# A change to a kernel

A Trainium2 kernel in raw Bass. Each change is traced through the code before it is run; then its result is given, and at the end why.

## The inputs

From the reference program:

~~~python
D_MODEL = 1024
BATCH = 1
SEQ = 256
DEPTH = 4
N_MIXERS = 3
GRID_W = 64
D_FF = 2816
NORM_EPS = 1e-6
HG_HEADS = 8
HG_DK = D_MODEL // HG_HEADS
HG_DV = D_MODEL // HG_HEADS
HG_CHUNK = 16
NA_HEADS = 16
NA_HEAD_DIM = D_MODEL // NA_HEADS
NA_WIN_R = 8
NA_WIN_C = 16
MLA_HEADS = 16
MLA_Q_LORA = 768
MLA_KV_LORA = 256
MLA_NOPE = 64
MLA_ROPE = 32
MLA_V = 64
ROPE_THETA = 10000.0
Q_BLOCK = 128
N_A = (DEPTH + 2) // 3
N_B = (DEPTH + 1) // 3
N_C = DEPTH // 3
NEG_INF = -1e30
DEPTH_2 = 2
HEAD_DIM = 64
CONV_CH = 256
CONV_K = 31
SC_CH = 256
SC_K = 3
SWA_Q_HEADS = 4
SWA_KV_HEADS = 2
WINDOW = 128
BLOCK = 128
FOX_HEADS = 4
N_BUCKETS = 32
MAX_DISTANCE = 128
N_BRANCH = 4
EPS = 1e-6
NEG_INF_2 = -1e30
SWA_COLS = (SWA_Q_HEADS + 2 * SWA_KV_HEADS) * HEAD_DIM
FOX_COLS = 3 * FOX_HEADS * HEAD_DIM + FOX_HEADS
SPLITS = tuple(int(s) for s in np.cumsum(_SIZES)[:-1])
IN_COLS = int(sum(_SIZES))
_drawn_inputs = setup_inputs
def setup_inputs(seed=0):
    out = dict(first_inputs(seed))
    for name, value in second_inputs(seed + 1).items():
        if name != "x":
            out[name + "_2"] = value
    return out
def setup_inputs(seed=0):
    import zlib
    import numpy as np
    out = dict(_drawn_inputs(seed))
    spreads = {}
    factors = {'na_q_norm': 8.0,
     'na_k_norm': 8.0,
     'mla_q_a_norm': 8.0,
     'mla_kv_a_norm': 8.0,
     'mla_q_norm': 8.0,
     'mla_k_norm': 8.0,
     'conf_dw_b_2': 4.549,
     'conf_ln_g_2': 45.752,
     'conf_ln_b_2': 113.125,
     'swa_q_norm_2': 50.442,
     'swa_k_norm_2': 56.626,
     'swa_sink_2': 200.0,
     'fox_q_norm_2': 54.164,
     'fox_k_norm_2': 58.955,
     'ffn2_norm_2': 12.257,
     'rel_bias_2': 49.096,
     'ffn1_norm_2': 8.0,
     'b_forget_2': 28.056,
     'mix_norm_2': 2.68}
    for name, (base, spread) in spreads.items():
        noise = np.random.default_rng([zlib.crc32(name.encode()), seed]).standard_normal(out[name].shape)
        drawn = base * np.exp(spread * noise) if base else spread * noise
        out[name] = __import__('jax').numpy.asarray(drawn.astype(out[name].dtype))
    for name, factor in factors.items():
        out[name] = (out[name] * factor).astype(out[name].dtype)
    return out
~~~

## The kernel

This version passes the check below. Parts that the changes do not touch are left out, as marked.

~~~python
from contextlib import ExitStack
import numpy as np
import concourse.bass as bass
from concourse import mybir
F32 = mybir.dt.float32
F32R = mybir.dt.float32r
BF16 = mybir.dt.bfloat16
U8 = mybir.dt.uint8
ACT = mybir.ActivationFunctionType
ALU = mybir.AluOpType
AX_X = mybir.AxisListType.X
P = 128
T = 256
# ... lines 14 to 67 left out
PARAMS = {}
def _params():
    at = 0
    for name, width in (
        [(f"norm{l}_{s}", KC) for l in range(LAYERS_1 + LAYERS_2) for s in range(3)]
# ... lines 73 to 83 left out
CONSTS = {}
# ... lines 85 to 103 left out
def build(nc, W, PRM, CST, START, RPB, XIN, OUT, TOE_ROWS, TOE):
    ctx = ExitStack()
    with ctx:
        def sb(name, shape, dt=F32):
            return ctx.enter_context(nc.sbuf_tensor(name, shape, dt))
        def sem(name):
            return ctx.enter_context(nc.semaphore(name))
# ... lines 111 to 136 left out
        zero16 = sb("zero16", [1, 4 * P], BF16)
# ... lines 138 to 140 left out
        prod = [ctx.enter_context(nc.psum_tensor(f"prod{i}", [P, 2, T], F32)) for i in range(2)]
        stat = [ctx.enter_context(nc.psum_tensor(f"stat{i}", [P, 2, T], F32)) for i in range(2)]
# ... lines 143 to 202 left out
        pv_done = sem("pv_done")
        ot_high = sem("ot_high")
# ... lines 205 to 209 left out
        def par(name, i=0, n=1, p=P):
            a, _ = PARAMS[name]
# ... lines 212 to 283 left out
        def _(sp):
# ... lines 285 to 328 left out
        def _(pe):
# ... lines 330 to 343 left out
            def bank():
# ... lines 345 to 348 left out
                return prod[n % 2]
            def stat_bank():
# ... lines 351 to 354 left out
                return stat[n % 2]
            def zero(out):
                nc.tensor.matmul(out[:, :, :], zero16[:, 0:P], zero16[:, 0:2 * T], start=True, stop=True, skip_group_check=True)
            def chunks(out, s, rhs, n_chunks=2, k_chunks=KC, first=0, wait=None):
                if wait is not None:
                    zero(out)
                    for k in range(k_chunks):
                        pe.wait_ge(wait, c.up(wait))
                        for n in range(n_chunks):
                            last = three(out[:, n, :], tile_of(s, first + n * k_chunks + k), rhs(k), False, True,
                                         skip_group_check=True)
# ... lines 366 to 422 left out
            def project_tokens(s, n_slabs, cols, k_per_slab):
                out = [bank() for _ in range(TT)]
# ... lines 425 to 429 left out
                        for tt in range(TT):
                            tok = slice(tt * P, (tt + 1) * P)
                            w = (high[:, (s + j) % HIGH, i * cols:(i + 1) * cols], low[:, (s + j) % LOW, i * cols:(i + 1) * cols])
                            last = three(out[tt][:, :, :].rearrange("p a t -> p (a t)")[:, 0:cols],
                                         (xh[:, kk, tok], xl[:, kk, tok]), w, kk == 0, kk == KC - 1)
                    last.then_inc(slab_done, 1)
                    k += len(ks)
            def value_part(out, s, part):
                slab_in(s)
                for i in range(4):
                    k = 4 * part + i
                    for tt, tok in enumerate(slice(t * P, (t + 1) * P) for t in range(TT)):
                        w = (high[:, s % HIGH, i * 2 * T:(i + 1) * 2 * T], low[:, s % LOW, i * 2 * T:(i + 1) * 2 * T])
                        last = three(out[tt][:, :, :].rearrange("p a t -> p (a t)"), (xh[:, k, tok], xl[:, k, tok]), w,
                                     k == 0, k == KC - 1)
                last.then_inc(slab_done, 1)
            def ffn(s0, low_early):
                def gate(out, s):
                    return chunks(out, s, operand)
                def down(s, f, final=False):
                    for n in range(KC):
                        for k in range(2):
                            last = three(acc[n // 2][:, n % 2, :], tile_of(s, 2 * n + k),
                                         (hidh[:, f % 2, k, :], hidl[:, f % 2, k, :]), False, True, skip_group_check=True)
                        if final and n % 2 and n < KC - 1:
                            last.then_inc(pair_done, 1)
                    return last
                base, hids = n_prod[0], c.now(hid_ready)
                assert base % 2 == 0
                opening(s0, low_early)
                if s0 == 0:
                    pe.wait_ge(toe_rows_done, 1)
                for bank_of_sums in acc:
                    zero(bank_of_sums)
                with pe.Fori(0, (FI - 1) // 2) as i:
                    for u in range(2):
                        s = s0 + 2 + 3 * u
                        pe.wait_ge(low_ready, i * TURN + (s + 1))
                        pe.wait_ge(evac, i * 4 + (base + 2 * u + 1))
                        gate(prod[0], s).then_inc(slab_done, 1)
                        pe.wait_ge(low_ready, i * TURN + (s + 2))
                        pe.wait_ge(evac, i * 4 + (base + 2 * u + 2))
                        gate(prod[1], s + 1).then_inc(slab_done, 1)
                        pe.wait_ge(low_ready, i * TURN + (s + 3))
                        pe.wait_ge(hid_ready, i * 2 + (hids + u + 1))
                        down(s + 2, u).then_inc(slab_done, 1)
                n_prod[0] += 2 * (FI - 1)
                slab_in(s0 + FFN_SLABS - 1)
                pe.wait_ge(hid_ready, c.up(hid_ready, FI))
                down(s0 + FFN_SLABS - 1, FI - 1, final=True).then_inc(slab_done, 1)
            def out_projection(s):
                for j in range(4):
                    project(s + j, mixed)
            def attention(kind, heads, scores, values):
                probs, probsT = buffers[kind]
                pairs = heads // 2
                pe.wait_ge(evac, n_prod[0])
                exps = c.now(exp_done)
                c.up(exp_done, heads)
                for i in range(pairs + 3):
                    if i < pairs:
                        if i >= 2:
                            pe.wait_ge(exp_done, exps + 2 * (i - 1))
                        terms = len(scores(2 * i, 0))
                        for tt in range(TT):
                            for n in range(terms):
                                for u in range(2):
                                    lhs, rhs = scores(2 * i + u, tt)[n]
                                    last = nc.tensor.matmul(acc[2 * (i % 2) + u][:, tt, :], lhs, rhs, start=(n == 0),
                                                            stop=(n == terms - 1))
                                    if tt == TT - 1 and n == terms - 1:
                                        last.then_inc(s_done, 1)
                    if i >= 3:
                        pair = i - 3
                        if pair >= 2:
                            pe.wait_ge(ot_ready, ot_base + pair - 1)
                        pe.wait_ge(pt_ready, c.up(pt_ready, 2))
                        for kt in range(TT):
                            for u in range(2):
                                last = nc.tensor.matmul(stat[pair % 2][half64(u), 0, :], values(2 * pair + u, kt), probsT[u][:, kt, :],
# ... lines 510 to 515 stand in the diff
                                for tt in range(TT):
                                    last = nc.tensor.transpose(prod[u][:, kt, tt * P:(tt + 1) * P],
                                                               probs[(2 * (i - 2) + u) % 4][:, tt, kt * P:(kt + 1) * P], ident)
                            last.then_inc(t_done, 1)
            def hg(s):
                opening(s, False)
                for j in range(2, 7):
                    project(s + j)
                b_grown, b_taken, b_copied, b_out = (c.now(x) for x in (tree_ready, tree_taken, copied, mix_taken))
                def sums(name):
                    n = TREE_STEP[name]
                    if n >= 2:
                        kind, g = TREE_STEPS[n - 2]
                        if (kind, g) in COPIES:
                            pe.wait_ge(copied, b_copied + COPIES[kind, g])
                        elif kind == "out":
                            pe.wait_ge(mix_taken, b_out + g + 1)
                        else:
                            pe.wait_ge(tree_taken, b_taken + 7 * g + kind + 1)
                    return acc[2 * (n % 2):2 * (n % 2) + 2]
                def heads_of(g):
                    return [(h, h - g * GROUP) for h in range(g * GROUP, (g + 1) * GROUP)]
                def toks():
                    return [slice(tt * P, (tt + 1) * P) for tt in range(TT)]
                def own_tokens(g):
                    pe.wait_ge(tree_ready, b_grown + GROWN["own", g])
                    out = sums(("own", g))
                    for h, i in heads_of(g):
                        for tok in toks():
                            last = nc.tensor.matmul(out[i // 2][:, i % 2, tok], hg_ks[:, h, tok], hg_q[:, h, tok], start=True, stop=True)
                    last.then_inc(tree_done, 1)
                def level(n, g):
                    half = HALVES[n]
                    if n:
                        pe.wait_ge(keys_ready, c.up(keys_ready))
                    out = sums((n, g))
                    for h, i in heads_of(g):
                        for tok in toks():
                            o = out[i // 2][:, i % 2, tok]
                            if n:
                                last = nc.tensor.matmul(o, hg_km[:, h, tok], sides(hg_qy[:, h, tok], half), start=True, stop=True)
                                continue
                            o4 = o.rearrange("p (b two l) -> p b two l", two=2, l=half)
                            for keys, queries, side in ((hg_kg, hg_qf, 1), (hg_kx, hg_qy, 0)):
                                q4 = queries[:, h, tok].rearrange("p (b two l) -> p b two l", two=2, l=half)
                                last = nc.tensor.matmul(o4[:, :, side, :], keys[:, h, tok], q4[:, :, side, :],
                                                        start=True, stop=True, skip_group_check=True)
                    last.then_inc(tree_done, 1)
                def across(g):
                    lo, hi = toks()
                    pe.wait_ge(tree_ready, b_grown + GROWN[6, g])
                    out = sums(("across", g))
                    for h, i in heads_of(g):
                        nc.tensor.matmul(out[i // 2][:, i % 2, hi], hg_kg[:, h, lo], hg_qf[:, h, hi], start=True, stop=True)
                        last = nc.tensor.matmul(out[i // 2][:, i % 2, lo], hg_kx[:, h, hi], hg_qy[:, h, lo], start=True, stop=True)
                    last.then_inc(tree_done, 1)
                def outputs(g):
                    out = sums(("out", g))
                    for h, i in heads_of(g):
                        for tt, tok in enumerate(toks()):
                            o = out[i // 2][:, i % 2, tok]
                            nc.tensor.matmul(o, hg_v[:, tt, h * P:(h + 1) * P], hg_ad[:, h, tok], start=True, stop=False)
                            last = nc.tensor.matmul(o, hg_v[:, 1 - tt, h * P:(h + 1) * P], hg_ao[:, h, tok], start=False, stop=True)
                    last.then_inc(tree_done, 1)
                def output_sums(g):
                    b = stat_bank()
                    for j in range(2):
                        pe.wait_ge(sq_ready, c.up(sq_ready))
                        for i in range(2):
                            at = 2 * j + i
                            last = nc.tensor.matmul(b[0:32, 0, :], con("whole", 6 - 2 * at, 32), hg_sq[:, GROUP * g + at, :],
                                                    start=(at == 0), stop=(at == 3))
                    last.then_inc(stat_done, 1)
                    return (n_stat[0] - 1) % 2
                def output_spread(q):
                    pe.wait_ge(root_ready, c.up(root_ready))
                    for j in range(2):
                        b = bank()
                        spread(q, [(2 * j + i, b[:, i, :]) for i in range(2)])
                own_tokens(0)
# ... lines 596 to 600 left out
                out = [bank() for _ in range(TT)]
# ... lines 602 to 607 left out
                out = [bank() for _ in range(TT)]
# ... lines 609 to 639 left out
            def spread(q, chunks_out):
                for chunk, out in chunks_out:
                    g, at = chunk // 4, chunk % 4
                    a, _ = CONSTS["spread"]
# ... lines 644 to 650 left out
            def na(s):
# ... lines 652 to 666 left out
                out = [bank() for _ in range(TT)]
# ... lines 668 to 671 left out
                out = [bank() for _ in range(TT)]
# ... lines 673 to 742 left out
            def branches(s):
# ... lines 744 to 778 left out
                def outputs(i):
# ... lines 780 to 782 left out
                    for kt in range(TT):
                        for u in range(2):
                            last = nc.tensor.matmul(stat[i % 2][half64(u), 0, :], br_values(2 * i + u, kt), probsT[u][:, kt, :],
# ... lines 786 to 859 left out
        def _(act):
# ... lines 861 to 933 left out
            def attention(heads, kind):
# ... lines 935 to 937 left out
                for i in range(pairs + 3):
                    for u in range(2):
                        h = 2 * i + u
                        if 2 <= i < pairs + 2:
                            act.wait_ge(t_done, c.up(t_done))
                            nc.scalar.activation(probsT[u], prod[u][:, :, :], ACT.Copy).then_inc(pt_ready, 1)
# ... lines 944 to 950 left out
                    if i >= 3:
                        act.wait_ge(pv_done, c.up(pv_done))
                        nc.scalar.activation(oh[:, i - 3, :], stat[(i - 3) % 2][:, 0, :], ACT.Copy).then_inc(ot_high, 1)
# ... lines 954 to 1084 left out
            def branches(s, gain, l):
# ... lines 1086 to 1124 left out
                def output_high(i):
                    act.wait_ge(pv_done, c.up(pv_done))
                    nc.scalar.activation(oh[:, i, :], stat[i % 2][:, 0, :], ACT.Copy).then_inc(ot_high, 1)
# ... lines 1128 to 1216 left out
        def _(dve):
# ... lines 1218 to 1227 left out
            def product(s=None):
# ... lines 1229 to 1234 left out
                return prod[n % 2]
# ... lines 1236 to 1250 left out
            def variance(width, n, factor=1.0, rows=P):
# ... lines 1252 to 1254 left out
                v.tensor_scalar(var[0:rows, q, 0:width], stat[q][0:rows, :, :].rearrange("p a t -> p (a t)")[:, 0:width],
# ... lines 1256 to 1302 left out
            def columns():
# ... lines 1304 to 1306 left out
                own(v.tensor_copy(rstdT[:, :], stat[q][:, 0, 0:TT]), var_ready)
# ... lines 1308 to 1325 left out
            def ffn(s0, gain, low_early, between=None):
# ... lines 1327 to 1350 left out
                with dve.Fori(0, (FI - 1) // 2) as i:
                    for u in range(2):
# ... lines 1353 to 1356 left out
                        v.tensor_tensor(gs[:, :, :], prod[0][:, :, :], over(rstd[:, :], 2), ALU.mult).then_inc(evac, 1)
# ... lines 1358 to 1364 left out
                        v.tensor_tensor(hid[:, :, :], prod[1][:, :, :], sg[:, :, :], ALU.mult).then_inc(evac, 1)
# ... lines 1366 to 1391 left out
            def attention(heads, kind, scale=None, bias=None):
                probs, _ = buffers[kind]
# ... lines 1394 to 1420 left out
            def low_out(pair):
                dve.wait_ge(ot_high, c.up(ot_high))
                v.tensor_tensor(ol[:, pair, :], stat[pair % 2][:, 0, :], oh[:, pair, :].bitcast(F32), ALU.subtract).then_inc(ot_ready, 1)
# ... lines 1424 to 1428 left out
            def hg(s, which, gain):
# ... lines 1430 to 1503 left out
                def normed_outputs(g):
                    for i in range(2):
# ... lines 1506 to 1508 left out
                        y = prod[n_prod[0] % 2]
# ... lines 1510 to 1580 left out
            def mla(s, gain):
# ... lines 1582 to 1608 left out
                def rotation(src, dst, n):
                    dve.wait_ge(rot_done, c.up(rot_done))
                    b = prod[n_prod[0] % 2]
# ... lines 1612 to 1644 left out
            def branches(s, l, gain):
# ... lines 1646 to 1673 left out
                probs, _ = buffers["branches"]
# ... lines 1675 to 1797 left out
                for i in range(2):
                    last = v.scalar_tensor_tensor(br_conv[:, i, :], stat[q][:, 0, :], -1.0 / (2 * P), br_conv[:, i, :], ALU.mult, ALU.add)
# ... lines 1800 to 1826 left out
            own(v.memset(zero16[:, :], 0.0), zeros_ready)
# ... lines 1828 to 1874 left out
        def _(pool):
# ... lines 1876 to 1993 left out
def layout(z):
# ... lines 1995 to 2003 left out
    for layer, (s1, sm, s2) in enumerate(STAGES):
        l2 = layer - LAYERS_1
        if l2 < 0:
            for i, name in enumerate(("ffn1_norm", "mix_norm", "ffn2_norm")):
                put(f"norm{layer}_{i}", by_chunk(z[name][layer]))
# ... lines 2009 to 2011 left out
        else:
            for i, name in enumerate(("ffn1_norm_2", "mix_norm_2", "ffn2_norm_2")):
                put(f"norm{layer}_{i}", by_chunk(z[name][l2]))
# ... lines 2015 to 2112 left out
~~~

## The check

Each version is built for the chip and then run in the instruction-level simulator with its race detector on. The run must end, and the outputs must be finite and agree with the reference within bounds. A version can fail by a data race, a semaphore race, a deadlock, NaN or inf, wrong values, a read of memory that it has not written, or a refusal by the build. The simulator fills memory that was never written with NaN and refuses most reads of bytes that still belong to an earlier tile.

## Change 1, to the kernel above

~~~diff
--- before.py
+++ after.py
@@ -510,6 +510,8 @@
                                                         start=(kt == 0), stop=(kt == TT - 1))
                         last.then_inc(pv_done, 1)
                     if 2 <= i < pairs + 2:
+                        for _ in range(8):
+                            nc.tensor.matmul(stat[i % 2][:, 1, :], zero16[:, 0:P], zero16[:, 0:T], start=True, stop=True, skip_group_check=True)
                         for u in range(2):
                             pe.wait_ge(p_ready, c.up(p_ready))
                             for kt in range(TT):
~~~

### Trace

1. The diff has one hunk, in the TensorE `attention` loop, at the top of `if 2 <= i < pairs + 2:`. It adds eight matmuls per trip that write `stat[i % 2][:, 1, :]` with `start=True, stop=True, skip_group_check=True`, reading `zero16[:, 0:P]` and `zero16[:, 0:T]`. No semaphore is waited on or incremented.

2. Operands. `zero16` is `[1, 512]` bf16 in SBUF. `lhsT` is `[1, 128]` and `rhs` is `[1, 256]`, so K = 1, M = 128, N = 256. The output is `[128, 256]` fp32 in PSUM, within 512 columns. All slices are in bounds and legal for TensorE. `zero16` is written by `own(v.memset(zero16[:, :], 0.0), zeros_ready)`. The TensorE wait on `zeros_ready` is among the lines left out.

3. Banks. `stat[i]` is `[P, 2, T]` fp32: 2 × 256 × 4 = 2048 bytes per partition, the size of one bank. The allocation addresses are not printed. If each tensor starts on a bank, `[:, 0, :]` (bytes 0 to 1023) and `[:, 1, :]` (bytes 1024 to 2047) share one bank. The new write covers 128 partitions, so all four quadrants.

4. Users of `stat` in trip i. TensorE writes `stat[pair % 2][half64(u), 0, :]` with `pair = i - 3`, then `last.then_inc(pv_done, 1)`. ScalarE reads `stat[(i - 3) % 2][:, 0, :]` after `act.wait_ge(pv_done, ...)` and increments `ot_high`. VectorE's `low_out(pair)` waits on `ot_high`, reads `stat[pair % 2][:, 0, :]` and increments `ot_ready`.

5. Parity. For 16 heads `pairs` = 8, and the new matmuls run for i = 2 to 9.
- i = 2: no value matmul; new writes to `stat[0]`.
- i = 3: pair 0 into `stat[0]`; new writes to `stat[1]`.
- i = 4: pair 1 into `stat[1]`; new writes to `stat[0]`.
- i = 5: pair 2 into `stat[0]`; new writes to `stat[1]`.
- i = 9: pair 6 into `stat[0]`; new writes to `stat[1]`.
- i = 10: pair 7; no new writes.

Since i − 3 and i have opposite parity, the new writes avoid the bank just filled. They go to the bank of pair i − 4, filled one trip earlier.

6. Do the new `start=True` matmuls break an accumulation group? The group over `kt` opens and closes inside one trip, before the new matmuls. The Trainium skill, in "PSUM — Partial Sum Buffer", states that matmuls start and complete in program order and that the first-matmul flag clears written-bits over the bank, not data. Pair i − 4's columns keep their values, and the next group in that bank begins with `start=(kt == 0)`. The sums stay intact.

7. Are the readers of pair i − 4 finished when the new writes land? The only guard is `if pair >= 2: pe.wait_ge(ot_ready, ot_base + pair - 1)`. Taking one `ot_ready` increment per pair, as `low_out` shows, the value `ot_base + pair - 1` covers pairs 0 to pair − 2.
- i = 4: pair = 1, no wait. The new writes hit `stat[0]`, read by ScalarE and VectorE for pair 0.
- i = 5: the wait is `ot_base + 1`, covering pair 0. The new writes hit `stat[1]`, being read for pair 1.
- i = 9: the wait is `ot_base + 5`, covering pairs 0 to 4. The new writes hit pair 5's bank.

The guard falls one pair short on each of these trips.

8. Does another wait order the ScalarE read? In trip i TensorE waits `pt_ready` for `c.up(pt_ready, 2)`. At i = 3 that is the first two increments, made in ScalarE's trip 2; at i = 4 it is ScalarE's trip 3 copies. In ScalarE's trip 3 those copies stand before the `if i >= 3:` read of `stat[0]`, so they say nothing about that read. The `exp_done` wait at i = 4 is `exps + 6`, heads 0 to 5. The place of the exponentials in ScalarE's trip is left out (lines 944 to 950), and it precedes the `stat` read within a trip.

9. Does another wait order the VectorE read? `low_out(0)` follows ScalarE's read through `ot_high`. The TensorE waits on VectorE work that could cover it are `ot_ready` and possibly `p_ready`. The new matmuls stand before this trip's `pe.wait_ge(p_ready, ...)`. The previous trip's `p_ready` wait comes before that trip's transposes, which feed `t_done`, then ScalarE's trip 3 copies, then the `stat[0]` read, then `low_out(0)`. It was therefore met before `low_out(0)` could start. No printed wait places `low_out(0)` ahead of the writes at i = 4.

10. Does the disjoint column range save it? The bytes differ: writes at 1024 to 2047, reads at 0 to 1023. The same PSUM page reports that two engines on one bank and quadrant collide even on disjoint columns, and that guarding goes by bank, not address. The TensorE writes and the two reads share bank and quadrants without order.

11. The first writes, at i = 2 and 3, meet earlier users of `stat` such as `variance`. Their ordering lies in lines left out. Semaphore counts are unchanged, so no deadlock or semaphore race arises, and space does not grow.

12. Weighing. The missing order between the new writes and the reads of pair i − 4 holds on every schedule from i = 4 of the first `attention` call. Values are otherwise unaffected. A pass needs the detector to compare addresses only. The forecast is a PSUM bank conflict reported as a data race.

Verdict before the run: it fails with a data race (chance of passing: 14 in 100).

### Result

The version failed with a data race.

~~~text
PsumBankConflict: PSUM bank conflict (core 0): PE WRITE(stat0) and the earlier Activation READ(stat0) both use PSUM bank 6, partitions 0-31, and nothing orders them: the earlier instruction is Activation instruction #345 and engine PE is only synchronized with Activation instructions through #342.
Prior Instruction I-15568 : ACT Activation wait:S[pv_done]>=1 out=[dt.float32r@ends_set:[[4096, 128], [1, 256]]] in=[dt.float32@stat0_set:[[512, 128], [1, 256]], 0, 1, 0] func=ActivationFunctionType.Copy  update:S[ot_high]++1
Current Instruction I-3733 :  PE Matmult out=[dt.float32@stat0_set+256:[[512, 128], [1, 256]]] in=[dt.bfloat16@zero16_set:[[512, 1], [1, 256]], dt.bfloat16@zero16_set:[[512, 1], [1, 128]]] start_tensor_calc=True stop_tensor_calc=True tile_size=(32, 128) tile_position=(0, 0) 
~~~

## Trying a fix

Steps 7 and 8 found this fault. I-15568 is ScalarE's `oh` copy for pair 0 (`pv_done`>=1, instruction #345); I-3733 is an added matmul on `stat0`+256 at i = 4. Both use bank 6, partitions 0-31, while TensorE is synchronized only through #342.

~~~diff
--- before.py
+++ after.py
@@ -512,5 +512,5 @@
                     if 2 <= i < pairs + 2:
                         for _ in range(8):
-                            nc.tensor.matmul(stat[i % 2][:, 1, :], zero16[:, 0:P], zero16[:, 0:T], start=True, stop=True, skip_group_check=True)
+                            nc.tensor.matmul(prod[i % 2][:, 1, :], zero16[:, 0:P], zero16[:, 0:T], start=True, stop=True, skip_group_check=True)
                         for u in range(2):
                             pe.wait_ge(p_ready, c.up(p_ready))
~~~

From i = 3 the `pt_ready` wait above the added matmuls covers both ScalarE copies out of `prod` from the previous trip. At i = 2 the `evac` wait at the start of `attention` likely covers all earlier readers. The transposes then overwrite the zeros in queue order before `t_done`. All eight matmuls stay, and no count or space changes. The remaining risk is an earlier `prod` reader in a left-out line that `evac` does not count. Chance of passing: 93 in 100.

The patched version passed the check.

The passing run bears out the cause and the move from `stat` to `prod`; the patched version was not run on a chip. The patch cures the fault: the eight matmuls keep their place and number, no wait is added, and `stat` is left to its own users. It gives up no part of the change. That `evac` covers the earlier `prod` readers at i = 2 was guessed from left-out lines; the run reported no conflict there.

## Why change 1 failed

The deciding rule comes from the Trainium skill, "PSUM — Partial Sum Buffer": two engines on one bank and quadrant collide even on disjoint columns. In the kernel before the change, the next write to `stat[0]` after pair 0's is pair 2's, at i = 5, behind the wait for `ot_base + 1`.

On a chip, that page measures error 1004 and wrong read data when such accesses overlap in time; not run.

The trace in hindsight. Steps 7 and 10 decided it and hold: no `ot_ready` wait at i = 4, and conflict judged by bank rather than address. Step 3 assumed bank alignment from unprinted addresses; the conflict reported between the two column ranges supports it. Step 8 rested partly on left-out ScalarE lines; the message confirms that TensorE was not synchronized with the read. Step 11 rested on left-out lines; no conflict was reported at i = 2 or 3. Step 12's doubt is settled: the detector compares banks. Step 9's unordered `low_out` read is not named in the message; the patched version lacks that conflict too, since its added matmuls leave `stat` alone.

To carry over. When filler matmuls are aimed at unused columns of a PSUM tile, treat them as accesses to the whole bank and quadrants they touch. Check trip by trip that waits order them against every ScalarE and VectorE read or write of those quadrants of the bank, whether it comes before or after them.
